# A change to a kernel

A Trainium2 kernel in raw Bass. Each change is traced through the code before it is run; then its result is given, and at the end why.

## The inputs

From the reference program:

~~~python
D_MODEL = 1024
BATCH = 1
SEQ = 1024
DEPTH = 1
HEAD_DIM = 64
N_SB_HEADS = 6
DIL_GROUPS = ((128, 1), (512, 4), (2048, 16))
HG = 2
N_DIL_HEADS = HG * len(DIL_GROUPS)
N_X_HEADS = 4
N_MEM = 256
D_FF = 2816
N_BUCKETS = 32
MAX_DISTANCE = 2048
Q_BLOCK = 128
EPS = 1e-6
N_BRANCH = 3
SB_W = N_SB_HEADS * HEAD_DIM
DIL_W = N_DIL_HEADS * HEAD_DIM
DIL_OUT_W = HG * HEAD_DIM
X_W = N_X_HEADS * HEAD_DIM
IN_COLS = 3 * SB_W + 3 * DIL_W + X_W + N_BRANCH * D_MODEL
kernel_name = "hybrid_gated_stickbreak_dilated_memory_macaron"
_drawn_inputs = setup_inputs
def setup_inputs(seed: int = 0) -> dict:
    key = jax.random.key(seed)
    ks = jax.random.split(key, 24)
    f32 = jnp.float32
    def w(k, shape, fan_in, mult=1.0):
        return jax.random.normal(k, shape, f32) * (mult * fan_in ** -0.5)
    def gain(k, shape):
        return 1.0 + 0.05 * jax.random.normal(k, shape, f32)
    return {
        "x": jax.random.normal(ks[0], (BATCH, SEQ, D_MODEL), f32),
        "mem": jax.random.normal(ks[1], (BATCH, N_MEM, D_MODEL), f32),
        "rel_bias": 0.2 * jax.random.normal(ks[2], (N_BUCKETS, N_DIL_HEADS), f32),
        "ffn1_norm": gain(ks[3], (DEPTH, D_MODEL)),
        "ffn1_w_gu": w(ks[4], (DEPTH, D_MODEL, 2 * D_FF), D_MODEL),
        "ffn1_w_down": w(ks[5], (DEPTH, D_FF, D_MODEL), D_FF),
        "mix_norm": gain(ks[6], (DEPTH, D_MODEL)),
        "mem_norm": gain(ks[7], (DEPTH, D_MODEL)),
        "w_in": w(ks[8], (DEPTH, D_MODEL, IN_COLS), D_MODEL),
        "w_mem_kv": w(ks[9], (DEPTH, D_MODEL, 2 * X_W), D_MODEL),
        "dil_q_gain": gain(ks[10], (DEPTH, HEAD_DIM)),
        "dil_k_gain": gain(ks[11], (DEPTH, HEAD_DIM)),
        "x_q_gain": gain(ks[12], (DEPTH, HEAD_DIM)),
        "x_k_gain": gain(ks[13], (DEPTH, HEAD_DIM)),
        "w_br_sb": w(ks[14], (DEPTH, SB_W, D_MODEL), SB_W),
        "w_br_dil": w(ks[15], (DEPTH, DIL_OUT_W, D_MODEL), DIL_OUT_W),
        "w_br_x": w(ks[16], (DEPTH, X_W, D_MODEL), X_W),
        "w_out": w(ks[17], (DEPTH, D_MODEL, D_MODEL), D_MODEL),
        "ffn2_norm": gain(ks[18], (DEPTH, D_MODEL)),
        "ffn2_w_gu": w(ks[19], (DEPTH, D_MODEL, 2 * D_FF), D_MODEL),
        "ffn2_w_down": w(ks[20], (DEPTH, D_FF, D_MODEL), D_FF),
    }
def setup_inputs(seed=0):
    import zlib
    import numpy as np
    out = dict(_drawn_inputs(seed))
    spreads = {}
    factors = {'rel_bias': 26.037,
     'ffn1_norm': 2.728,
     'mem_norm': 8.0,
     'dil_q_gain': 8.0,
     'dil_k_gain': 8.0,
     'x_q_gain': 8.0,
     'x_k_gain': 8.0,
     'ffn2_norm': 3.089}
    for name, (base, spread) in spreads.items():
        noise = np.random.default_rng([zlib.crc32(name.encode()), seed]).standard_normal(out[name].shape)
        drawn = base * np.exp(spread * noise) if base else spread * noise
        out[name] = jnp.asarray(drawn.astype(out[name].dtype))
    for name, factor in factors.items():
        out[name] = (out[name] * factor).astype(out[name].dtype)
    return out
~~~

## The kernel

This version passes the check below. Parts that the changes do not touch are left out, as marked.

~~~python
from contextlib import ExitStack
import numpy as np
import concourse.bass as bass
from concourse import mybir
P = 128
D = 1024
S = 1024
DT = D // P
FF = 2816
FT = FF // P
MEM = 256
MB = MEM // P
# ... lines 13 to 17 left out
GT = 2
NGRP = FT // GT
NRAW, NW = 2, 3
# ... lines 21 to 35 left out
MERGE = [(0, b) for b in range(3)] + [(1, b) for b in range(3)]
# ... lines 37 to 45 left out
def merge_free(m, b):
    c, pair = MERGE.index((m, b)), merge_pair(m, b)
    return max((i + 1 for i in range(c) if merge_pair(*MERGE[i]) == pair), default=0)
# ... lines 49 to 81 left out
    return proj_pair(n) if n >= PR_DIL else 3 if n < PR_SB else 2
PAIR_STEPS, SB_STEPS = 12, 36
def sb_step(s):
    p, i = divmod(s, PAIR_STEPS)
    c, j = (1, 7 - i) if i < 8 else (0, 11 - i)
    return p, c, j, max(j * P - 512 * c, 0)
def on_edge(s):
    return sb_step(s)[2] >= 4 * sb_step(s)[1]
def edges_before(s):
    return sum(on_edge(i) for i in range(s))
def chain_first(s):
    return s % PAIR_STEPS in (0, 8)
def chain_last(s):
    return s % PAIR_STEPS in (7, 11)
def chains_before(s):
    return sum(chain_last(i) for i in range(s))
BESIDE = 9
# ... lines 99 to 104 stand in the diff
    return half is not None and half // 2 % 3 == 2
def xq_at(s):
    return (s - 28) // 2 if s >= 28 and s % 2 == 0 else None
def is_qk(half):
    return half is not None and half < 12 and half // 2 % 3 < 2
def halves_before(half, kind):
    return sum(kind(i) for i in range(half))
def layer(nc, x, mem, weights, gains, head_gains, rel_bias, consts, onehot, out):
    ctx = ExitStack()
    with ctx:
        base = -(-nc.sbuf_base // 64) * 64
        def at(name, off, shape, dt=F32):
            return nc.alloc_sbuf_tensor_at(name, shape, dt, offset=base + off)
        def sem(name):
            return ctx.enter_context(nc.semaphore(name))
        K = 1024
        XT = 0
        HH, HL = 32 * K, 64 * K
        RAW = 96 * K
        WH, WL = RAW + 4 * K * NRAW, RAW + 4 * K * (NRAW + NW)
        MISC = WL + 4 * K * NW
        AR = MISC + 7936
        xT = at("xT", XT, [P, DT, S])
# ... lines 128 to 130 left out
        w_hi = at("w_hi", WH, [P, NW, 8, P], F32R)
        w_lo = at("w_lo", WL, [P, NW, 8, P], F32R)
        cst = at("cst", MISC, [P, 7, P])
        ident, _, _, ones, head_ones, sb_open, sb_shut = (cst[:, i, :] for i in range(7))
# ... lines 135 to 144 left out
        m_nat = at("m_nat", AR + 8 * K, [P, MB, D])
        m_sq = at("m_sq", AR + 44 * K, [P, D])
# ... lines 147 to 152 left out
        a_hi = at("a_hi", AR, [P, 2 * GT, S], F32R)
        a_lo = at("a_lo", AR + 16 * K, [P, 2 * GT, S], F32R)
# ... lines 155 to 178 left out
        sb_a = [at(f"sb_a{i}", o, [P, 2, 512])
                for i, o in enumerate((XT + 24 * K, XT + 28 * K, AR + 48 * K, AR + 52 * K, AR + 28 * K, AR + 32 * K))]
# ... lines 181 to 208 left out
        y_nat = at("y_nat", HH, [P, 8, D])
        ps = ctx.enter_context(nc.psum_tensor("ps", [P, 4, 1024], F32))
# ... lines 211 to 223 left out
        hi_done, split_done, unit_done = sem("hi_done"), sem("split_done"), sem("unit_done")
# ... lines 225 to 234 left out
        down_done, down_added = sem("down_done"), sem("down_added")
# ... lines 236 to 244 left out
        sb_kept, sb_tri, sb_added, sb_rest, sb_a_ready, sb_av, sb_o = (
            sem(f"sb_{n}") for n in ("kept", "tri", "added", "rest", "a_ready", "av", "o"))
        bs_done, bs_copied, bs_turned, bs_v, qk_hi_done, qk_done = (
            sem(n) for n in ("bs_done", "bs_copied", "bs_turned", "bs_v", "qk_hi_done", "qk_done"))
        xq_square, xq_sums, xq_kept, xq_ln, xq_rstd, xq_newton, xq_final = (
            sem(f"xq_{n}") for n in ("square", "sums", "kept", "ln", "rstd", "newton", "final"))
        d_z, d_biased, d_exp, d_turned, d_pT_ready, d_pv, d_taken, d_o = (
            sem(f"d_{n}") for n in ("z", "biased", "exp", "turned", "pT_ready", "pv", "taken", "o"))
        d_st_out, d_st_in, d_f_out, d_f_in = (sem(f"d_{n}") for n in ("st_out", "st_in", "f_out", "f_in"))
        d_lowest, d_gaps, d_weighed, d_dens, d_total, d_inverse, d_factor, d_mixed = (
            sem(f"d_{n}") for n in ("lowest", "gaps", "weighed", "dens", "total", "inverse", "factor", "mixed"))
        xa_z, xa_low, xa_exp, xa_rden, xa_prob = (
            sem(f"xa_{n}") for n in ("z", "low", "exp", "rden", "prob"))
        xa_turned, xa_pT, xa_pv, xa_o = (sem(f"xa_{n}") for n in ("turned", "pT", "pv", "o"))
        o_hi_done, o_split = sem("o_hi_done"), sem("o_split")
        mg_taken, gate_done, gated_sum = sem("mg_taken"), sem("gate_done"), sem("gated_sum")
        br_done = sem("br_done")
# ... lines 262 to 268 stand in the diff
        def at_turn(k, i, step=BODY):
            return k if i is None else step * i + k
        def o_tile(i):
            return o_sb[:, i, :] if i < 3 else o_dil[:, :] if i == 3 else o_x[:, i - 4, :]
        def merged_tile(m):
            return merged[:, (m + 4) % DT, :]
        def gate_tile(m, b):
            return gate1[:, b - 1, :] if m == 1 and b else gate[:, 3 if m == 1 else b, :]
        def v_dil(g):
            return d_v[:, g - 1] if g else d_v2
        def proj_dest(n):
            if n < 2:
                return mkT[:, n, :]
            if n < 4:
                return mv[:, :, (n - 2) * P:(n - 1) * P]
            if n < PR_DIL:
                return pr_x[n - PR_SB][:, :] if n < PR_SB + 2 else sb_v[0][:, :, :]
# ... lines 286 to 293 left out
            if s == SB_STEPS - 1:
                return sb_a_end
            return sb_a[s % 4 + (2 if s % 4 > 1 and s >= 2 * PAIR_STEPS else 0)]
        def carry(h):
            return ps[:, 2, 512 * h:512 * h + 512]
        sb_out_bank, beside_bank = ps[:, 3, 0:512], ps[:, 3, 512:1024]
        def xq_bank(q):
            return beside_bank if q < 3 else ps[:, 0, 0:512]
        def xq_sums_kept(q):
            return xq_kept_last[:] if q == 3 else xq_kept_sums[:, q % 2, :]
        def half_of(half):
            b, c = divmod(half, 2)
            return b, slice(512 * c, 512 * c + 512)
        def qk_tile(half, low):
            b, cols = half_of(half)
            return sb_qk[:, (1 + b // 3) % 2, 2 * (b % 3) + low, cols]
        def rests_before(s):
# ... lines 311 to 316 stand in the diff
            return a.rearrange("q (r e p) -> q p e r", r=4, e=2)
        def in_slots(a):
            return a.rearrange("q (r e p) -> q r e p", r=4, e=2)
        def is_residue(n):
            return n >= PR_DIL and ((n - PR_DIL) % 3 > 0 or n >= PR_DIL + 6)
        def d_block(n):
            return n % 2, n % 16 // 2, n >= 16
        def d_width(n):
            head, i, residue = d_block(n)
            return RES if residue else NAT if i else P
        def d_bias(n):
            head, i, residue = d_block(n)
            a = i % 2 * RES if residue else BIAS_W - d_width(n)
            return bias[:, head, a:a + d_width(n)]
        def d_stat(kind, n):
            head, i, residue = d_block(n)
            c = i % 2 * 4 + i // 2 if residue else i
# ... lines 334 to 339 left out
        def _(sp):
            sp.dma_start(x_nat[:, 0, 0:4], x[0:512, 0:P].rearrange("(b p) c -> p b c", p=P)).then_inc(x0_in, 16)
            sp.dma_start(raw[:, 0, 0:P], weights[0][:, 0:P]).then_inc(raw0_in, 16)
            sp.dma_start(x_nat[:, 0, 4:8], x[512:S, 0:P].rearrange("(b p) c -> p b c", p=P)).then_inc(x_in[0], 16)
            sp.dma_start(raw[:, 0, P:], weights[0][:, P:]).then_inc(raw_in[0], 16)
            for k in range(1, DT):
                sp.dma_start(x_nat[:, k], x[:, k * P:(k + 1) * P].rearrange("(b p) c -> p b c", p=P)).then_inc(x_in[k], 16)
                if k < NRAW:
                    sp.dma_start(raw[:, k, :], weights[k]).then_inc(raw_in[k], 16)
            sp.dma_start(m_nat[:], mem.rearrange("(b p) d -> p b d", p=P)).then_inc(mem_in, 16)
            sp.dma_start(cst[:, 1:7, :], consts[:, 1:7, :]).then_inc(cst_in, 16)
            sp.dma_start(hg_raw[:], head_gains).then_inc(hgain_in, 16)
            with sp.Fori(1, UNITS // NRAW) as i:
                for r in range(NRAW):
                    sp.wait_ge(split_done, NRAW * i + r - NRAW + 1)
                    sp.dma_start(raw[:, r, :], weights[bass.ds(NRAW * i + r, 1)].rearrange("a p n -> p (a n)")
                                 ).then_inc(raw_in[r], 16)
            for m in range(DT - 1):
# ... lines 358 to 368 stand in the diff
            def square_sums(r):
                for k in range(1, DT):
                    pool.wait_ge(sq_done, DT * r + k + 1)
                    if k > 1:
                        pool.wait_ge(acc_done, (DT - 1) * r + k - 1)
                    nc.gpsimd.tensor_tensor(acc[:], acc[:], sq[:, k % 2, :], ALU.add).then_inc(acc_done, 1)
                if r:
                    pool.wait_ge(acc_hi_done, r)
                    nc.gpsimd.tensor_tensor(acc_lo[:], acc[:], acc_hi[r][:].bitcast(F32), ALU.subtract).then_inc(acc_split, 1)
            square_sums(0)
            square_sums(1)
            def sb_mask(s):
                edge = slice(sb_step(s)[3], sb_step(s)[3] + P)
                l, z = sb_l[:, s % 2, :, edge], sb_weights_of(s)[:, :, edge]
                pool.wait_ge(sb_exp, s + 1)
                nc.gpsimd.tensor_tensor(l, l, sb_open.unsqueeze(1).to_broadcast([P, 2, P]), ALU.mult).then_inc(sb_exp_masked, 1)
                pool.wait_ge(sb_kept, s + 1)
# ... lines 386 to 391 left out
            for s in range(SB_STEPS):
                if on_edge(s):
                    sb_mask(s)
                if xq_at(s) is not None:
# ... lines 396 to 425 left out
        def _(act):
            def split_hi(k, i=None):
                if i is None and k >= UNITS:
# ... lines 429 to 431 left out
                nc.scalar.activation(w_hi[:, k % NW].rearrange("p a b -> p (a b)"), raw[:, k % NRAW, :],
                                     ACT.Copy).then_inc(hi_done, 1)
            def square(r, k):
                if k > 2:
                    act.wait_ge(acc_done, 7 * r + k - 2)
                nc.scalar.activation(sq[:, k % 2, :] if k else acc[:], xT[:, k, :], ACT.Square).then_inc(sq_done, 1)
# ... lines 438 to 440 left out
            def gain_hi(k, gain):
                nc.scalar.activation(h_hi[:, k, :], xT[:, k, :], ACT.Copy, scale=g32[:, gain, k:k + 1]).then_inc(h_hi_done, 1)
# ... lines 443 to 456 left out
            def ffn(f, u0):
# ... lines 458 to 461 left out
                with act.Fori(0, (NGRP - 1) // 2) as i:
# ... lines 463 to 470 left out
            def proj_square(n):
# ... lines 472 to 478 left out
                elif kind == "norm":
# ... lines 480 to 482 left out
                elif kind == "copy":
# ... lines 484 to 513 left out
            act.dma_start(ident, consts[:, 0, :]).then_inc(ident_in, 16)
# ... lines 515 to 521 left out
            for k in range(DT):
                if k == 0:
                    act.wait_ge(raw0_in, 16)
                    nc.scalar.activation(w_hi[:, 0, 0, :], raw[:, 0, 0:P], ACT.Copy).then_inc(w0_hi_done, 1)
                    act.wait_ge(x0_taken, 1)
                    nc.scalar.activation(h_hi[:, 0, 0:512], xT[:, 0, 0:512], ACT.Copy, scale=g32[:, 0, 0:1]).then_inc(h0_hi_done, 1)
                    act.wait_ge(xT_done, 1)
                    nc.scalar.activation(h_hi[:, 0, 512:S], xT[:, 0, 512:S], ACT.Copy, scale=g32[:, 0, 0:1]).then_inc(h_hi_done, 1)
                    act.wait_ge(raw_in[0], 16)
                    nc.scalar.activation(w_hi[:, 0, 1:DT, :].rearrange("p a b -> p (a b)"), raw[:, 0, P:], ACT.Copy).then_inc(hi_done, 1)
# ... lines 532 to 574 left out
            for k in range(DT):
                act.wait_ge(down_added, DT * (NGRP - 1) + k + 1)
# ... lines 577 to 582 left out
            act.dma_start(x_keep[:, :], xT[:, :, :].rearrange("p k s -> p (k s)")).then_inc(x_kept, 16)
# ... lines 584 to 606 left out
            def qk_hi(half):
                b, cols = half_of(half)
                act.wait_ge(bs_copied, half + 1)
                nc.scalar.activation(qk_tile(half, 0), pr_x[b % 3][:, cols], ACT.Copy).then_inc(qk_hi_done, 1)
            def xq_squares(q):
                b, cols = half_of(12 + q)
                act.wait_ge(bs_copied, 12 + q + 1)
                after(act, xq_sums, q - 1)
                nc.scalar.activation(xq_sq[:, (q + 1) % 2, :], x_q[:, b - 6, cols], ACT.Square).then_inc(xq_square, 1)
                nc.scalar.activation(xq_sq_hi[:, (q + 1) % 2, :], x_q[:, b - 6, cols], ACT.Square).then_inc(xq_square_hi, 1)
            def xq_factor(q):
                cols = half_of(q)[1]
                act.wait_ge(xq_kept, q + 1)
                after(act, xq_final, q - 1)
                nc.scalar.activation(pr_x[1][:, cols], xq_sums_kept(q), ACT.Ln, bias=eps_h[:, 0:1]).then_inc(xq_ln, 1)
                act.wait_ge(xq_ln, q + 1)
                nc.scalar.activation(pr_x[1][:, cols], pr_x[1][:, cols], ACT.Exp, scale=-0.5).then_inc(xq_rstd, 1)
                act.wait_ge(xq_rstd, 2 * q + 1)
                nc.scalar.activation(pr_x[0][:, cols], pr_x[1][:, cols], ACT.Square).then_inc(xq_rstd, 1)
# ... lines 626 to 629 left out
            for s in range(SB_STEPS):
# ... lines 631 to 638 left out
                if xq_at(s + 2) is not None and s + 2 < SB_STEPS:
# ... lines 640 to 715 left out
            act.preload_act_table_set("natural_log_exp_and_others")
            for m in range(DT):
                split_hi(U_OUT + m + AHEAD)
                if m < DT - 1:
                    act.wait_ge(x_added, m + 1)
                    square(2, m)
            for k in range(DT):
                if k < DT - 1:
                    act.wait_ge(out_read, k + 1)
                else:
                    act.wait_ge(x_added, DT)
                    square(2, DT - 1)
                gain_hi(k, 2)
            sums_hi(2)
            rstd(2)
            ffn(1, U_FFN2)
            for m in range(DT - 1):
# ... lines 733 to 742 stand in the diff
            def split_lo(k, i=None):
                if i is None and k >= UNITS:
                    return
                dve.wait_ge(hi_done, at_turn(k, i) + 1)
                nc.vector.tensor_tensor(w_lo[:, k % NW].rearrange("p a b -> p (a b)"), raw[:, k % NRAW, :],
                                        w_hi[:, k % NW].rearrange("p a b -> p (a b)").bitcast(F32),
                                        ALU.subtract).then_inc(split_done, 1)
            def gain_lo(r, k, gain):
                dve.wait_ge(h_hi_done, DT * r + k + 1)
                nc.vector.scalar_tensor_tensor(out=h_lo[:, k, :], in0=xT[:, k, :], scalar=g32[:, gain, k:k + 1],
                                               in1=h_hi[:, k, :].bitcast(F32), op0=ALU.mult, op1=ALU.subtract
                                               ).then_inc(h_ready, 1)
            def newton_rstd(r, between=None):
                dve.wait_ge(rstd_done, 2 * r + 2)
                nc.vector.scalar_tensor_tensor(out=sq[:, 0, :], in0=ps[:, 3, :], scalar=D * EPS, in1=sq[:, 0, :],
                                               op0=ALU.add, op1=ALU.mult).then_inc(newton, 1)
                if between:
# ... lines 760 to 776 left out
            def glu_tile(k, t, slot, i=None, between=None):
# ... lines 778 to 781 left out
                glu_product(t, slot, i, between)
            def glu_product(t, slot, i=None, between=None):
# ... lines 784 to 788 left out
                nc.vector.tensor_copy(a_hi[:, slot, :], glu[:, t % 2, :]).then_inc(a_hi_done, 1)
# ... lines 790 to 792 left out
                nc.vector.tensor_tensor(a_lo[:, slot, :], glu[:, t % 2, :], a_hi[:, slot, :].bitcast(F32),
                                        ALU.subtract).then_inc(a_ready, 1)
            def add_tile(g, k, m, i=None):
# ... lines 796 to 799 left out
                nc.vector.tensor_tensor(xT[:, m, :], xT[:, m, :], ps[:, 2 + m % 2, :], ALU.add).then_inc(down_added, 1)
# ... lines 801 to 806 left out
                        finish(m)
                split_lo(k + AHEAD, i)
            def ffn(f, u0, finish=None):
                t0, g0, u1 = FT * f, NGRP * f, u0 + 2 * GT
                if f:
                    for q in range(GT):
                        glu_tile(u0 + 2 * q + 1, t0 + q, q)
                with dve.Fori(0, (NGRP - 1) // 2) as i:
                    for half in range(2):
                        k = u1 + 3 * GT * half
                        g, last = g0 + half, k + 3 * GT - 1
                        for q in range(GT):
                            glu_tile(k + 2 * q + 1, t0 + GT * (1 + half) + q, GT * (1 - half) + q, i,
                                     (lambda: add_tile(g, last, 0, i)) if q == GT - 1 else None)
                        add_down(g, last, 1, i)
                if not f:
                    add_down(g0 + NGRP - 1, u0 + FFN_UNITS - 1, finish=finish)
# ... lines 824 to 836 stand in the diff
                pr_sq, pr_rs, pr_vT = pr_mem if n < PR_SB else pr_x
                dve.wait_ge(unit_done, proj_unit(n) + 1)
                src = ps[:, proj_pair(n), proj_from(n):proj_from(n) + w]
                if kind == "turn":
                    after(dve, pr_aux, aux_before(n))
                to = pr_vT[:, 0:w] if kind == "turn" else proj_dest(n)
                if is_residue(n):
                    nc.vector.tensor_tensor(in_slots(to), by_residue(src), by_residue(rB[:]), ALU.mult).then_inc(pr_copied, 1)
                elif n < PR_SB:
                    nc.vector.tensor_copy(to, src).then_inc(pr_copied, 1)
                elif n == PR_SB:
                    nc.vector.scalar_tensor_tensor(out=to, in0=src, scalar=HD ** -0.5, in1=rB[:],
                                                   op0=ALU.mult, op1=ALU.mult).then_inc(pr_copied, 1)
                else:
                    nc.vector.tensor_tensor(to, src, rB[:], ALU.mult).then_inc(pr_copied, 1)
            def proj_final(n):
                kind, w = PROJ[n]
# ... lines 854 to 870 left out
                elif kind == "turn":
# ... lines 872 to 885 left out
            nc.vector.memset(eps_d[:], D * EPS).then_inc(consts_ready, 1)
# ... lines 887 to 889 left out
            nc.vector.tensor_scalar(g32[:], g_raw[:], float(D) ** 0.5, None, ALU.mult).then_inc(gains_ready, 1)
            dve.wait_ge(gains_ready, 1)
            def take_x(k):
                dve.wait_ge(x_turned, k + 1)
                nc.vector.tensor_copy(xT[:, k, :], ps[:, 2 + k % 2, :]).then_inc(xT_done, 1)
            dve.wait_ge(x0_turned, 1)
            nc.vector.tensor_copy(xT[:, 0, 0:512], ps[:, 2, 0:512]).then_inc(x0_taken, 1)
            dve.wait_ge(x_turned, 1)
            nc.vector.tensor_copy(xT[:, 0, 512:S], ps[:, 2, 512:1024]).then_inc(xT_done, 1)
# ... lines 899 to 965 left out
            def sb_softplus(s, ahead=None, between=None):
# ... lines 967 to 979 left out
                elif s >= 2:
# ... lines 981 to 996 left out
            def beside_copy(half):
                b, cols = half_of(half)
# ... lines 999 to 1002 left out
                to = x_q[:, b - 6, cols] if b in (6, 7) else pr_x[b % 3][:, cols]
                if b < 6 and b % 3 == 0:
                    nc.vector.scalar_tensor_tensor(out=to, in0=beside_bank, scalar=HD ** -0.5, in1=rB[:, cols],
                                                   op0=ALU.mult, op1=ALU.mult).then_inc(bs_copied, 1)
                else:
                    nc.vector.tensor_tensor(to, beside_bank, rB[:, cols], ALU.mult).then_inc(bs_copied, 1)
            def qk_lo(half):
                b, cols = half_of(half)
                dve.wait_ge(qk_hi_done, 2 + halves_before(half + 1, is_qk))
                nc.vector.tensor_tensor(qk_tile(half, 1), pr_x[b % 3][:, cols], qk_tile(half, 0).bitcast(F32),
                                        ALU.subtract).then_inc(qk_done, 1)
            def v_out(half):
                b, cols = half_of(half)
                c = half % 2
                dve.wait_ge(bs_turned, halves_before(half + 1, is_v))
                to = sb_v[(1 + b // 3) % 2] if b < 6 else v_dil(0)
                nc.vector.tensor_copy(to[:, 4 * c:4 * c + 4, :],
# ... lines 1020 to 1025 left out
            def xq_scale(q):
                t, cols = half_of(q)
                sq, rs = pr_x[0][:, cols], pr_x[1][:, cols]
# ... lines 1029 to 1031 left out
                nc.vector.scalar_tensor_tensor(out=x_q[:, t, cols], in0=x_q[:, t, cols], scalar=hg[:, 2:3], in1=rs,
# ... lines 1033 to 1036 left out
                nc.vector.tensor_tensor(x_q[:, t, cols], x_q[:, t, cols], sq, ALU.mult).then_inc(xq_final, 1)
# ... lines 1038 to 1041 left out
            for s in range(SB_STEPS):
                if s and s != 2:
                    sb_add(s - 1)
                if half_done(s) is not None:
# ... lines 1046 to 1057 left out
                elif is_v(half_done(s)) and xq_at(s) is None:
# ... lines 1059 to 1074 left out
            for n in range(9):
# ... lines 1076 to 1089 left out
                if n < 8:
                    pair, quarter = divmod(n, 4)
                    dve.wait_ge(xa_pv, n + 1)
                    nc.vector.tensor_copy(o_x[:, pair, 256 * quarter:256 * quarter + 256], bank(2)[:, 0:256]).then_inc(xa_o, 1)
# ... lines 1094 to 1104 left out
            def d_take(q):
                src, to = d_group(q)
                dve.wait_ge(d_pv, 8 * q + 8)
                nc.vector.tensor_copy(to, src).then_inc(d_taken, 1)
# ... lines 1109 to 1161 left out
            def gate_branch(m, b):
# ... lines 1163 to 1167 left out
                to = merged_tile(m) if b == 0 else gate_tile(m, b)
                nc.vector.tensor_tensor(to, gate_tile(m, b), ps[:, merge_pair(m, 3 + b), :], ALU.mult).then_inc(mg_taken, 1)
# ... lines 1170 to 1178 left out
            for at_, i in enumerate((0, 1, 2, 4, 5)):
# ... lines 1180 to 1191 left out
            for m in range(2, DT):
# ... lines 1193 to 1196 left out
                for i, b in enumerate(BR_TURN):
# ... lines 1198 to 1205 left out
            for m in range(DT):
# ... lines 1207 to 1213 left out
                nc.vector.tensor_tensor(xT[:, m, :], x_back[:, m, :], ps[:, 3 - m % 2, :], ALU.add).then_inc(x_added, 1)
# ... lines 1215 to 1219 left out
        def _(pe):
            def mm(o, a, b, start, stop):
                return pe.matmul(o, a, b, start=start, stop=stop, skip_group_check=True)
            def product(pair, slot, hi, lo, width, tiles=DT, w0=0, there=None, k0=0, k1=None, read=None, to=0):
                halves = [(c, min(c + 512, width)) for c in range(0, width, 512)]
                for k in range(k0, tiles if k1 is None else k1):
# ... lines 1226 to 1228 left out
                    for c, d in halves:
                        mm(ps[:, pair, to + c:to + d], w_hi[:, slot, w0 + k, :], hi(k)[:, c:d], first, False)
                        mm(ps[:, pair, to + c:to + d], w_hi[:, slot, w0 + k, :], lo(k)[:, c:d], False, False)
                    for c, d in halves:
                        last = mm(ps[:, pair, to + c:to + d], w_lo[:, slot, w0 + k, :], hi(k)[:, c:d], False, final)
                    if read is not None and k < tiles - 1:
                        last.then_inc(read, 1)
                return last
            def high_high(pair, slot, k):
                for c in (0, 512):
                    mm(ps[:, pair, c:c + 512], w_hi[:, slot, k, :], h_hi[:, k, c:c + 512], k == 0, False)
            def rest_high(pair, slot, k, final=False):
                for c in (0, 512):
                    last = mm(ps[:, pair, c:c + 512], w_lo[:, slot, k, :], h_hi[:, k, c:c + 512], False, final)
                return last
            def high_rest(pair, slot, k, final=False):
                for c in (0, 512):
                    last = mm(ps[:, pair, c:c + 512], w_hi[:, slot, k, :], h_lo[:, k, c:c + 512], False, final)
                return last
            def streamed(pair, slot, hi_done_of, lo_done_of, base):
                for k in range(DT + 2):
                    if k < DT:
                        pe.wait_ge(hi_done_of, base + k + 1)
                        high_high(pair, slot, k)
                        rest_high(pair, slot, k)
                    if k >= 2:
                        pe.wait_ge(lo_done_of, base + k - 1)
                        last = high_rest(pair, slot, k - 2, k == DT + 1)
# ... lines 1257 to 1261 left out
            def gate_or_up(part, k, t, i=None):
                pe.wait_ge(split_done, at_turn(k, i) + 1)
                after(pe, (gate_scaled, up_scaled)[part], at_turn(t, i, 2 * GT))
                product(part, k % NW, hh, hl, S).then_inc(unit_done, 1)
            def gate_or_up_part(part, k, t, k0, k1):
                if k0 == 0:
                    pe.wait_ge(hi_done, k + 1)
                    after(pe, (gate_scaled, up_scaled)[part], t)
                for j in range(k0, k1):
                    high_high(part, k % NW, j)
                    high_rest(part, k % NW, j)
                if k0 == 0:
                    pe.wait_ge(split_done, k + 1)
                for j in range(k0, k1):
                    last = rest_high(part, k % NW, j, j == DT - 1)
# ... lines 1277 to 1287 left out
            def down(g, k, slot, i=None, finish=None):
                def whole(m, q, within=None):
                    s, pair = (k + q) % NW, 2 + m % 2
                    for c in (0, 512):
                        if c and within:
                            within()
                        mm(ps[:, pair, c:c + 512], w_hi[:, s, m, :], a_hi[:, slot + q, c:c + 512], q == 0, False)
                        mm(ps[:, pair, c:c + 512], w_hi[:, s, m, :], a_lo[:, slot + q, c:c + 512], False, False)
                    for c in (0, 512):
                        last = mm(ps[:, pair, c:c + 512], w_lo[:, s, m, :], a_hi[:, slot + q, c:c + 512], False, q == GT - 1)
                    return last
                pe.wait_ge(split_done, at_turn(k, i) + (GT if i is not None else 1))
                pe.wait_ge(a_ready, at_turn(GT * g, i, 2 * GT) + GT)
                if g == 0:
                    pe.wait_ge(toe_kept, 2)
                if i is None:
                    for m in range(2):
                        pe.wait_ge(down_added, DT * g + m - 1)
                        whole(m, 0)
                    pe.wait_ge(split_done, k + GT)
                    for m in range(2):
                        whole(m, 1).then_inc(down_done, 1)
                        if finish:
                            finish(m)
                for m in range(0 if i is not None else 2, DT):
                    pair = 2 + m % 2
# ... lines 1314 to 1328 stand in the diff
                    within = (lambda: finish(m)) if finish and m == DT - 2 else None
                    for q in range(GT):
                        last = whole(m, q, within if q == GT - 1 else None)
                    if m < DT - 1:
                        last.then_inc(down_done, 1)
                    else:
                        last.then_inc(unit_done, GT)
                    if finish and not within:
                        finish(m)
            def ffn(f, u0, r, finish=None):
                t0, g0, u1 = FT * f, NGRP * f, u0 + 2 * GT
                if f:
                    gate_up(u0, t0, between=lambda: norm_sum(r))
                    for q in range(1, GT):
                        gate_up(u0 + 2 * q, t0 + q)
                with pe.Fori(0, (NGRP - 1) // 2) as i:
                    for half in range(2):
# ... lines 1346 to 1349 left out
                down(g0 + NGRP - 1, u0 + FFN_UNITS - GT, 0, finish=finish)
            def norm_sum(r):
# ... lines 1352 to 1354 left out
                elif r == 1:
                    pe.wait_ge(down_added, DT * NGRP)
# ... lines 1357 to 1360 left out
                for c in (0, 512):
                    if r:
                        mm(ps[:, 3, c:c + 512], ones_r[:], acc_hi[r][:, c:c + 512], True, False)
                        last = mm(ps[:, 3, c:c + 512], ones_r[:], acc_lo[:, c:c + 512], False, True)
                    else:
                        last = mm(ps[:, 3, c:c + 512], ones_r[:].bitcast(F32), acc[:, c:c + 512], True, True)
                last.then_inc(ss_done, 1)
            def proj(n, hi, lo, there=None, k0=0, k1=DT):
# ... lines 1369 to 1384 left out
                last = product(proj_pair(n), proj_unit(n) % NW, hi, lo, w, there=there, k0=k0, k1=k1, to=proj_from(n))
                if k1 == DT:
                    last.then_inc(unit_done, 1)
            def proj_aux(n):
                kind, w = PROJ[n]
                pr_sq, pr_rs, pr_vT = pr_mem if n < PR_SB else pr_x
                i, a, to = count_before(("norm",), n), aux_before(n), aux_pair(n)
                if kind == "norm" and n >= PR_DIL:
                    pe.wait_ge(pr_sq_split, kept_before(n) + 1)
                    for c in (0, 512):
                        mm(ps[:, to, c:c + 512], head_r[:], sq_hi[:, c:c + 512], True, False)
                        last = mm(ps[:, to, c:c + 512], head_r[:], sq_lo[:, c:c + 512], False, True)
# ... lines 1397 to 1400 left out
                elif kind == "turn":
# ... lines 1402 to 1404 left out
                if kind == "norm":
                    for c in range(0, w, 512):
                        d = min(w, c + 512)
                        last = mm(ps[:, to, c:d], head_r[:].bitcast(F32), pr_sq[:, c:d], True, True)
                    last.then_inc(pr_aux, 1)
                elif kind == "turn":
                    for b in range(w // P):
                        last = pe.transpose(ps[:, to, b * P:(b + 1) * P], pr_vT[:, b * P:(b + 1) * P], ident)
                    last.then_inc(pr_aux, 1)
            def turn_x(k):
                pe.wait_ge(x_in[k], 16)
                after(pe, xT_done, k - 1)
                for b in range(8):
                    last = pe.transpose(ps[:, 2 + k % 2, b * P:(b + 1) * P], x_nat[:, k, b, :], ident)
# ... lines 1419 to 1421 left out
            for b in range(4):
                last = pe.transpose(ps[:, 2, b * P:(b + 1) * P], x_nat[:, 0, b, :], ident)
            last.then_inc(x0_turned, 1)
            pe.wait_ge(x_in[0], 16)
            for b in range(4, 8):
                last = pe.transpose(ps[:, 2, b * P:(b + 1) * P], x_nat[:, 0, b, :], ident)
# ... lines 1428 to 1430 left out
            mm(ps[:, 0, 0:512], w_hi[:, 0, 0, :], h_hi[:, 0, 0:512], True, False)
            for k in range(DT):
                pe.wait_ge(h_hi_done, k + 1)
                if k == 0:
                    mm(ps[:, 0, 512:1024], w_hi[:, 0, 0, :], h_hi[:, 0, 512:S], True, False)
# ... lines 1436 to 1440 left out
                elif k + 2 == DT:
                    pe.wait_ge(m_scaled, MB)
                    pe.wait_ge(xT_done, DT)
                    for c in range(DT):
                        for b in range(MB):
                            last = pe.transpose(ps[:, 2 + c // 4, (c % 4) * MEM + b * P:(c % 4) * MEM + (b + 1) * P],
                                                m_nat[:, b, c * P:(c + 1) * P], ident)
# ... lines 1448 to 1454 left out
                else:
                    for part in range(2):
                        high_high(part, part, k)
                    for part in range(2):
                        rest_high(part, part, k)
                    pe.wait_ge(h_ready, k)
                    for part in range(2):
                        high_rest(part, part, k - 1)
            pe.wait_ge(h_ready, DT)
            for part in range(2):
                high_rest(part, part, DT - 1, True).then_inc(unit_done, 1)
# ... lines 1466 to 1486 left out
            for g, _, _, w, c in TOE_KINDS:
                last = mm(ps[0:2, 2 + c // 1024, c % 1024:c % 1024 + w], rel[:, 2 * g:2 * g + 2], oh[:, c:c + w], True, True)
            last.then_inc(toe_done, 1)
            ffn(0, U_LOOP1 - 2 * GT, 0)
            def sb_scores(s):
# ... lines 1492 to 1495 left out
                for i, (k, q) in enumerate(((2, 0), (2, 1), (3, 0))):
                    for h in range(2):
                        r = h * HD
                        last = mm(ps[:, s % 2, 512 * h + a:512 * h + 512], sb_qk[r:r + HD, p % 2, k, j * P:(j + 1) * P],
                                  sb_qk[r:r + HD, p % 2, q, 512 * c + a:512 * c + 512], i == 0, i == 2)
                last.then_inc(sb_z, 1)
            def sb_within(s):
# ... lines 1503 to 1506 left out
                for h in range(2):
                    mm(carry(h)[:, a:], tri[:, 0, :], sp_hi[:, s % 2, h, a:], chain_first(s), False)
                pe.wait_ge(sb_lo, s + 1)
                for h in range(2):
                    last = mm(carry(h)[:, a:], tri[:, 0, :], sp_lo[:, s % 2, h, a:], False, True)
                last.then_inc(sb_tri, 1)
            def sb_carry(s):
# ... lines 1514 to 1517 left out
                for part in (sp_hi, sp_lo):
                    for h in range(2):
                        last = mm(carry(h)[:, a:], tri[:, 1, :], part[:, s % 2, h, a:], False, True)
                last.then_inc(sb_rest, 1)
            def sb_values(s):
# ... lines 1523 to 1528 left out
                for h in range(2):
                    r = h * HD
                    last = mm(sb_out_bank[r:r + HD, a:], sb_v[p % 2][:, j, r:r + HD], sb_weights_of(s)[:, h, a:], chain_first(s), j == 0)
                last.then_inc(sb_av, 1)
            def beside(half, k0, k1):
                b, cols = half_of(half)
                u = beside_unit(b)
                if k0 == 0:
# ... lines 1537 to 1541 left out
                    if xq_at(2 * half) is not None:
                        pe.wait_ge(xq_kept, xq_at(2 * half) + 1)
                for k in range(k0, k1):
                    mm(beside_bank, w_hi[:, u % NW, k, :], hh(k)[:, cols], k == 0, False)
                    mm(beside_bank, w_hi[:, u % NW, k, :], hl(k)[:, cols], False, False)
                    last = mm(beside_bank, w_lo[:, u % NW, k, :], hh(k)[:, cols], False, k == DT - 1)
                if k == DT - 1:
                    last.then_inc(unit_done if half % 2 else bs_done, 1)
            def v_turn(half):
                c = half % 2
                pe.wait_ge(bs_copied, half + 1)
                for b in range(4):
                    last = pe.transpose(beside_bank[:, b * P:(b + 1) * P], pr_x[2][:, 512 * c + b * P:512 * c + (b + 1) * P], ident)
                last.then_inc(bs_turned, 1)
            def xq_sum(q):
# ... lines 1557 to 1562 left out
                mm(xq_bank(q), head_r[:], xq_sq_hi[:, (q + 1) % 2, :], True, False)
                mm(xq_bank(q), head_r[:], xq_sq_lo[:, (q + 1) % 2, :], False, True).then_inc(xq_sums, 1)
# ... lines 1565 to 1569 left out
            def x_scores(n):
                pair, quarter = divmod(n, 4)
# ... lines 1572 to 1574 left out
                for b in (0, 2, 1, 3):
                    r, q0 = b // 2 * HD, (2 * quarter + b % 2) * P
                    last = mm(ps[:, 0, b * MEM:(b + 1) * MEM], x_q[r:r + HD, pair, q0:q0 + P], mkT[r:r + HD, pair, :], True, True)
# ... lines 1578 to 1584 left out
            for s in range(SB_STEPS):
# ... lines 1586 to 1599 left out
                if xq_at(s) is not None:
# ... lines 1601 to 1612 left out
            def x_turn(n):
# ... lines 1614 to 1616 left out
                for mb in range(MB):
                    for b in range(4):
                        last = pe.transpose(ps[:, 1, mb * 512 + b * P:mb * 512 + (b + 1) * P], x_p[:, b, mb * P:(mb + 1) * P], ident)
                    last.then_inc(xa_turned, 1)
            def x_values(n):
                for mb in range(MB):
                    pe.wait_ge(xa_pT, 2 * n + mb + 1)
                    for head in range(2):
                        r, c = head * HD, n // 4 * P + head * HD
                        last = mm(bank(2)[r:r + HD, 0:256], mv[:, mb, c:c + HD], x_pT[:, mb, 256 * head:256 * head + 256],
                                  mb == 0, mb == MB - 1)
                last.then_inc(xa_pv, 1)
            def d_scores(n):
                _, i, residue = d_block(n)
                own, other = slice(i * P, (i + 1) * P), slice(i // 2 * 2 * P, (i // 2 * 2 + 2) * P)
                after(pe, d_biased, n)
                for head in range(2):
                    r = head * HD
                    if residue:
                        mm(bank(head)[:, 0:P], d_qk[r:r + HD, 2, own], d_qk[r:r + HD, 5, own], True, True)
                    else:
                        mm(bank(head)[:, 0:d_width(n)], d_qk[r:r + HD, 0, own],
                           d_qk[r:r + HD, 3, max(i - 1, 0) * P:(i + 1) * P], True, True).then_inc(d_z, 1)
                if residue:
                    for head in range(2):
                        r = head * HD
                        mm(bank(head)[:, P:RES], d_qk[r:r + HD, 1, own], d_qk[r:r + HD, 4, other], True, True).then_inc(d_z, 1)
# ... lines 1644 to 1670 left out
            def d_turn(n):
                pe.wait_ge(d_exp, n + 1)
                after(pe, d_pT_ready, n - 1)
                for i in range(d_width(n) // P):
                    last = pe.transpose(bank(2 + n % 2)[:, i * P:(i + 1) * P], d_p[:, n % 3, i * P:(i + 1) * P], ident)
                last.then_inc(d_turned, 1)
            def d_values(n):
# ... lines 1678 to 1682 left out
                for j, (g, kb) in enumerate(held):
                    for head in range(2):
                        r = head * HD
                        last = mm(ps[r:r + HD, 3, i * P:(i + 1) * P], v_dil(g)[:, kb, r:r + HD],
# ... lines 1687 to 1727 left out
            pe.wait_ge(d_biased, DN)
            gate_part(1, 1)
            pe.wait_ge(d_pT_ready, DN)
            gate_part(1, 2)
            branches(0)
            branches(1)
            for m in range(2, DT):
                for b in range(3):
                    gate_part(m, b)
                branches(m)
            for m in range(DT):
                u = U_OUT + m
                pe.wait_ge(split_done, u + 1)
                if m >= 2:
                    pe.wait_ge(x_added, m - 1)
                if m == 0:
                    last = streamed(3, u % NW, mg_hi_done, mg_split, 0)
# ... lines 1745 to 1762 stand in the diff
        return dist
    f = np.float32
    large = exact + int(f(np.log(f(dist) / f(exact))) / f(np.log(farthest / exact)) * f(exact))
    return min(large, last)
def bias_onehot():
    t = np.zeros((33, TOE), np.float32)
    for g, zero, step, width, begin in TOE_KINDS:
        w, d = DIL[g]
        for y in range(width):
            dist = zero + step * (P - 1 - y)
            ok = 0 <= dist <= w and dist % d == 0
            t[t5_bucket(dist) if ok else 32, begin + y] = 1.0
    return t
def constants():
    i, j = np.arange(P)[:, None], np.arange(P)[None, :]
    one = np.ones((P, P))
    tiles = [i == j, -1.0 * (i >= j), -1.0 * (i < j), one, i // HD == j // HD, i < j, NEG * (i >= j)]
# ... lines 1780 to 1783 left out
def swiglu_units(w_gu, w_down):
# ... lines 1785 to 1789 left out
    for g in range(1, NGRP):
        units += gu(g) + down(g - 1)
    return units + down(NGRP - 1)
# ... lines 1793 to 1806 left out
def kernel(**inputs):
# ... lines 1808 to 1825 left out
    out = nc.dram_tensor("out_0", (S, D), F32, kind="ExternalOutput").ap()
    layer(nc, *args, out)
    r = _run(nc, [arrays], core_ids=[0])
    return r.results[0]["out_0"].reshape(1, S, D)
~~~

## The check

Each version is built for the chip and then run in the instruction-level simulator with its race detector on. The run must end, and the outputs must be finite and agree with the reference within bounds. A version can fail by a data race, a semaphore race, a deadlock, NaN or inf, wrong values, a read of memory that it has not written, or a refusal by the build. The simulator fills memory that was never written with NaN and refuses most reads of bytes that still belong to an earlier tile. The race detector takes semaphore waits and drains, with what follows from them, as order. Queue order serves between TensorE's matmuls and transposes, except in the row-tile case below; on another engine it does not order a compute instruction's write after an earlier compute instruction's read, whatever the distance. It also counts as data races, when nothing orders them, two engines on one PSUM bank and 32-partition quadrant, reads included; two matmuls from different row tiles of one tiling mode into one bank and quadrant; and two Pool instructions in which different Q7 cores both read or both write the same 16 partitions, the cores being counted from each operand's start partition. A wait on an engine's compute instruction covers its earlier compute instructions. Most reads of SBUF or PSUM bytes last written under another tensor's name are refused, padding included.

## Change 1, to the kernel above

~~~diff
--- before.py
+++ after.py
@@ -99,6 +99,7 @@
 assert 4 * BESIDE == SB_STEPS
 def beside_unit(b):
     return U_SB + 3 + b
+LAST_PARTS = ((0, 4), (4, 6), (6, 8))
 def half_done(s):
     return s // 2 - 1 if s % 2 == 0 and s else None
 def is_v(half):
@@ -262,7 +263,7 @@
         mg_hi_done, mg_split, out_read = sem("mg_hi_done"), sem("mg_split"), sem("out_read")
         x_added = sem("x_added")
         y_turned, y_ready, y_out = sem("y_turned"), sem("y_ready"), sem("y_out")
-        early_half = sem("early_half")
+        early_parts = sem("early_parts")
         def after(eng, s, value):
             if not isinstance(value, int) or value > 0:
                 eng.wait_ge(s, value)
@@ -311,6 +312,10 @@
             return s - chains_before(s)
         def bank(i):
             return ps[:, i // 2, (i % 2) * 512:(i % 2) * 512 + 512]
+        def last_sums(part):
+            return (ps[:, 3, 0:512], ps[:, 3, 512:768], ps[:, 2, 0:256])[part]
+        def last_turned(part):
+            return (ps[:, 1, 0:512], ps[:, 1, 512:768], ps[:, 2, 512:768])[part]
         def by_residue(a):
             return a.rearrange("q (p e r) -> q r e p", e=2, r=4)
         def from_residue(a):
@@ -358,11 +363,11 @@
                 sp.wait_ge(y_ready, m + 1)
                 sp.dma_start(out[:, m * P:(m + 1) * P].rearrange("(b p) c -> p b c", p=P),
                              y_nat[:, :, m * P:(m + 1) * P]).then_inc(y_out, 16)
-            for half in range(2):
-                sp.wait_ge(y_ready, DT + half)
-                sp.dma_start(out[half * 512:half * 512 + 512, D - P:D].rearrange("(b p) c -> p b c", p=P),
-                             y_nat[:, 4 * half:4 * half + 4, D - P:D]).then_inc(y_out, 16)
-            sp.wait_ge(y_out, 16 * (DT + 1))
+            for part, (b0, b1) in enumerate(LAST_PARTS):
+                sp.wait_ge(y_ready, DT + part)
+                sp.dma_start(out[b0 * P:b1 * P, D - P:D].rearrange("(b p) c -> p b c", p=P),
+                             y_nat[:, b0:b1, D - P:D]).then_inc(y_out, 16)
+            sp.wait_ge(y_out, 16 * (DT - 1 + len(LAST_PARTS)))
         @block.gpsimd
         def _(pool):
             pool.dma_start(rel[0:32, :], rel_bias).then_inc(rel_in, 16)
@@ -733,10 +738,10 @@
                 act.wait_ge(y_turned, m + 1)
                 nc.scalar.activation(y_nat[:, :, m * P:(m + 1) * P], ps[:, m % 2, :].rearrange("p (b c) -> p b c", c=P),
                                      ACT.Copy).then_inc(y_ready, 1)
-            for half in range(2):
-                act.wait_ge(y_turned, DT + half)
-                nc.scalar.activation(y_nat[:, 4 * half:4 * half + 4, D - P:D],
-                                     ps[:, (DT - 1) % 2, 512 * half:512 * half + 512].rearrange("p (b c) -> p b c", c=P),
+            for part, (b0, b1) in enumerate(LAST_PARTS):
+                act.wait_ge(y_turned, DT + part)
+                nc.scalar.activation(y_nat[:, b0:b1, D - P:D],
+                                     last_turned(part).rearrange("p (b c) -> p b c", c=P),
                                      ACT.Copy).then_inc(y_ready, 1)
         @block.vector
         def _(dve):
@@ -824,13 +829,13 @@
                     return
                 for m in range(DT - 1):
                     add_tile(g0 + NGRP - 1, u0 + FFN_UNITS - 1, m)
-                for half in range(2):
-                    cols = slice(512 * half, 512 * half + 512)
-                    if half:
+                for part, (b0, b1) in enumerate(LAST_PARTS):
+                    cols = slice(b0 * P, b1 * P)
+                    if b1 == 8:
                         dve.wait_ge(unit_done, UNITS)
                     else:
-                        dve.wait_ge(early_half, 1)
-                    nc.vector.tensor_tensor(xT[:, DT - 1, cols], xT[:, DT - 1, cols], ps[:, 2 + (DT - 1) % 2, cols],
+                        dve.wait_ge(early_parts, part + 1)
+                    nc.vector.tensor_tensor(xT[:, DT - 1, cols], xT[:, DT - 1, cols], last_sums(part),
                                             ALU.add).then_inc(down_added, 1)
             def proj_copy(n):
                 kind, w = PROJ[n]
@@ -1314,15 +1319,19 @@
                     if m >= 2 or i is None:
                         pe.wait_ge(down_added, at_turn(DT * g, i, 2 * DT) + m - 1)
                     if finish and m == DT - 1:
-                        for c in (0, 512):
+                        for part, (b0, b1) in enumerate(LAST_PARTS):
+                            cols, to = slice(b0 * P, b1 * P), last_sums(part)
                             for q in range(GT):
                                 s = (k + q) % NW
-                                mm(ps[:, pair, c:c + 512], w_hi[:, s, m, :], a_hi[:, slot + q, c:c + 512], q == 0, False)
-                                mm(ps[:, pair, c:c + 512], w_hi[:, s, m, :], a_lo[:, slot + q, c:c + 512], False, False)
-                                last = mm(ps[:, pair, c:c + 512], w_lo[:, s, m, :], a_hi[:, slot + q, c:c + 512], False, q == GT - 1)
-                            if c == 0:
-                                last.then_inc(early_half, 1)
+                                mm(to, w_hi[:, s, m, :], a_hi[:, slot + q, cols], q == 0, False)
+                                mm(to, w_hi[:, s, m, :], a_lo[:, slot + q, cols], False, False)
+                                last = mm(to, w_lo[:, s, m, :], a_hi[:, slot + q, cols], False, q == GT - 1)
+                            if b0 == 0:
+                                last.then_inc(early_parts, 1)
                                 finish(m)
+                            elif b1 < 8:
+                                last.then_inc(early_parts, 1)
+                                y_turn(m, 0)
                             else:
                                 last.then_inc(unit_done, GT)
                         return
@@ -1745,18 +1754,20 @@
                 else:
                     last = product(3 - m % 2, u % NW, hh, hl, S, read=out_read if m == DT - 1 else None)
                 last.then_inc(unit_done, 1)
-            def y_turn(m, b0=0, b1=8):
+            def y_turn(m, part=None):
+                b0, b1 = (0, 8) if part is None else LAST_PARTS[part]
                 if m >= 2:
                     pe.wait_ge(y_ready, m - 1)
                 else:
                     pe.wait_ge(glu_done, 2 * FT)
-                pe.wait_ge(down_added, DT * (2 * NGRP - 1) + m + 1 + b0 // 4)
+                pe.wait_ge(down_added, DT * (2 * NGRP - 1) + m + 1 + (part or 0))
+                to = ps[:, m % 2, :] if part is None else last_turned(part)
                 for b in range(b0, b1):
-                    last = pe.transpose(ps[:, m % 2, b * P:(b + 1) * P], xT[:, m, b * P:(b + 1) * P], ident)
+                    last = pe.transpose(to[:, (b - b0) * P:(b - b0 + 1) * P], xT[:, m, b * P:(b + 1) * P], ident)
                 last.then_inc(y_turned, 1)
             ffn(1, U_FFN2, 2, lambda m: y_turn(m - 1) if m else None)
-            y_turn(DT - 1, 0, 4)
-            y_turn(DT - 1, 4, 8)
+            y_turn(DT - 1, 1)
+            y_turn(DT - 1, 2)
 def t5_bucket(dist):
     exact, last, farthest = 16, 31, 2048
     if dist < exact:
~~~

### Trace

1. The hunks, in order.
- `LAST_PARTS = ((0, 4), (4, 6), (6, 8))`: new module constant, three runs of 128-column blocks.
- `early_half` becomes `early_parts`; the semaphore count does not change.
- `last_sums`, `last_turned`: new PSUM views. Numbering 2 KiB banks as 2*pair + half, the sums lie in banks 6, 7 (256 columns) and 4 (256 columns). The transposes lie in banks 2, 3 (256) and 5 (256).
- SP: three output DMAs for the last column tile, waits on `y_ready`, and the final `y_out` count.
- ACT: three copies from `last_turned` into `y_nat`, with waits on `y_turned`.
- DVE: three adds into `xT[:, 7]`, waiting on `early_parts` or `unit_done`.
- PE `down`: the last tile goes in three parts, with `y_turn(m, 0)` after part 1.
- PE `y_turn`: takes a part, a new target and a new `down_added` count; the tail calls are parts 1 and 2.

2. PE order near the end. Let B = DT * (2 * NGRP - 1), which is also DT * g for g = 2*NGRP-1. After tiles 0 and 1 the calls are `finish(0)` (nothing) and `finish(1)` = y_turn(0). Tile 2 is followed by y_turn(1), and so on. Tile 6 has y_turn(5) inside it, between its two 512-column chunks of the last q. Tile 7 starts with `pe.wait_ge(down_added, ... + m - 1)`, which is B+6, so the sums of tiles 0 to 5 have been taken. Then comes part 0 into bank 6, `early_parts` = 1, y_turn(6), part 1 into bank 7, `early_parts` = 2, y_turn(7, 0), part 2 into bank 4, `unit_done` += 2, y_turn(7, 1) and y_turn(7, 2).

3. Are banks 6 and 7 free for parts 0 and 1? Pair 3 last held tile 5. Its add raises `down_added` to B+6, awaited before part 0. When DVE reads part 0 in bank 6, PE writes pair 0 (y_turn(6)) or bank 7. No shared bank arises, because the split at column 512 is a bank edge.

4. Is bank 4 free for part 2? It held the first half of tile 6's sum. The printed wait at the tile's head covers only tile 5. y_turn(6) then waits for `down_added` of B+6+1 = B+7, the add of tile 6. y_turn(7, 0) waits for B+8. Both precede part 2 in PE's queue, so the read of bank 4 is finished. DVE may be reading part 1 in bank 7 meanwhile, another bank.

5. Accumulation in the narrow parts. With GT = 2, q = 0 opens with `q == 0` true on the w_hi by a_hi product, followed by five products without start. The Trainium skill's PSUM page says a first matmul clears the bits of its whole 2 KiB bank in the quadrants it writes. Could that hurt a live group? Part 1 opens bank 7 and part 2 opens bank 4, while part 0 is closed in bank 6. No other group is open in those banks. Each output is 256 or 512 fp32 columns inside one bank. Destination width equals that of `a_hi[:, slot + q, cols]`: 512, 256, 256. Product terms match the former code.

6. Where do the transposes go? y_turn(7, 0) writes bank 2 and waits `y_ready` >= 6. ACT's sixth copy is tile 5, the last reader of pair 1, so banks 2 and 3 are free. y_turn(7, 1) writes bank 3, covered by the same wait, while ACT may be reading bank 2. y_turn(7, 2) writes bank 5. That bank held tile 6's second half, read by DVE before B+7, and ACT has no unfinished work there by then. ACT may be reading bank 3 at that time. In the old layout both halves of pair 1 were the targets; here three distinct banks stop PE from waiting on ACT between parts.

7. Could a transpose into bank 5 overlap DVE reading bank 4? Different banks, and y_turn(7, 2) also waits for B+10, after that read.

8. The `down_added` counts by hand. DVE's seven `add_tile` calls reach B+7. Part 0 gives B+8, part 1 B+9, part 2 B+10. y_turn waits B + 7 + 1 + part, giving B+8, B+9, B+10. Each transpose reads `xT[:, 7, b*P:...]` for b in 0..3, 4..5, 6..7, exactly the columns of the finished add. The next add writes disjoint columns, so a read and a write of xT do not meet.

9. DVE waits. Part 0: b1 = 4, `early_parts` >= 1. Part 1: b1 = 6, >= 2. Part 2: b1 = 8, `unit_done` >= UNITS, reached by the unchanged increment of GT after part 2. Both semaphores are raised by PE alone in its order, so no different increment can satisfy a wait. The old name has no use left in any printed line.

10. Does any wait close a cycle? y_turn(7, 0) needs DVE's part 0, which needs `early_parts` = 1, raised before it in the queue. It needs ACT's copy of tile 5, which needs `y_turned` = 6 from y_turn(5), inside tile 6. y_turn(7, 1) needs DVE's part 1, already enabled by 2. y_turn(7, 2) needs `unit_done`, raised before both. No cycle appears.

11. ACT and SP counts. `y_turned` becomes 7 after y_turn(6), then 8, 9, 10; ACT waits DT + part, the same three values. `last_turned(part)` is 512, 256, 256 wide, so the rearrangement gives 4, 2, 2 blocks and matches `y_nat[:, b0:b1, D - P:D]`. The transposes use `(b - b0) * P` inside `to`: for part 1 columns 0 and 128, so blocks 4 and 5 land first and second. `y_ready` becomes 8, 9, 10 and SP waits for those. The DMAs cover rows 0:512, 512:768, 768:1024. Increments of `y_out` total 16 * (7 + 3) = 160, and the final wait is 16 * (8 - 1 + 3) = 160. Only the full sum is awaited, which suits the page's rule about DMAs sharing a semaphore.

12. Python names. `down` calls `y_turn`, defined later in the same PE function. ffn(0) passes no `finish`, so the branch is not taken before the definition; ffn(1) is called after it. `part or 0` handles None, and whole tiles keep the pair `ps[:, m % 2, :]`. The `return` follows all three parts. Operands stay fp32 or F32R with their earlier engines, and GpSimd and DMA do not touch PSUM.

13. Weighing. The riskiest new access is part 2's matmul into bank 4, which tile 6's sum occupied; y_turn(6)'s `pe.wait_ge(down_added, ...)` of B+7 closes it. The second is the transpose into bank 5, closed by the same count. The unseen body of `add_tile`'s waits is unchanged and serves tiles 0 to 6 as before. Nothing printed leaves a race, a miscount or a wrong column, so the forecast is that the version passes.

Verdict before the run: it passes the check (chance of passing: 95 in 100).

### Result

The version passed the check. It also gave the right result on a Trainium2 chip.

## Why change 1 passed

A near version failed with a data race:

~~~text
PsumBankConflict: PSUM bank conflict (core 0): DVE READ(ps) and the earlier PE WRITE(ps) both use PSUM bank 7, partitions 0-31, and nothing orders them: the earlier instruction is PE instruction #10347 and engine DVE is only synchronized with PE instructions through #10337.
Prior Instruction I-10350 :  PE Matmult out=[dt.float32@ps_set+3840:[[4096, 128], [1, 256]]] in=[dt.float32r@a_hi_71_set+1792:[[4096, 128], [1, 256]], dt.float32r@w_lo_54_set+896:[[3072, 128], [1, 128]]] start_tensor_calc=False stop_tensor_calc=True tile_size=(128, 128) tile_position=(0, 0)  update:S[unit_done]+=2
[cut]
~~~

From that version to this one (the hunks that bear on the fault; 2 others are left out):

~~~diff
--- before.py
+++ after.py
@@ -313,4 +313,8 @@
         def bank(i):
             return ps[:, i // 2, (i % 2) * 512:(i % 2) * 512 + 512]
+        def last_sums(part):
+            return (ps[:, 3, 0:512], ps[:, 3, 512:768], ps[:, 2, 0:256])[part]
+        def last_turned(part):
+            return (ps[:, 1, 0:512], ps[:, 1, 512:768], ps[:, 2, 512:768])[part]
         def by_residue(a):
             return a.rearrange("q (p e r) -> q r e p", e=2, r=4)
@@ -832,5 +836,5 @@
                     else:
                         dve.wait_ge(early_parts, part + 1)
-                    nc.vector.tensor_tensor(xT[:, DT - 1, cols], xT[:, DT - 1, cols], ps[:, 2 + (DT - 1) % 2, cols],
+                    nc.vector.tensor_tensor(xT[:, DT - 1, cols], xT[:, DT - 1, cols], last_sums(part),
                                             ALU.add).then_inc(down_added, 1)
             def proj_copy(n):
@@ -1316,11 +1320,11 @@
                         pe.wait_ge(down_added, at_turn(DT * g, i, 2 * DT) + m - 1)
                     if finish and m == DT - 1:
-                        for b0, b1 in LAST_PARTS:
-                            cols = slice(b0 * P, b1 * P)
+                        for part, (b0, b1) in enumerate(LAST_PARTS):
+                            cols, to = slice(b0 * P, b1 * P), last_sums(part)
                             for q in range(GT):
                                 s = (k + q) % NW
-                                mm(ps[:, pair, cols], w_hi[:, s, m, :], a_hi[:, slot + q, cols], q == 0, False)
-                                mm(ps[:, pair, cols], w_hi[:, s, m, :], a_lo[:, slot + q, cols], False, False)
-                                last = mm(ps[:, pair, cols], w_lo[:, s, m, :], a_hi[:, slot + q, cols], False, q == GT - 1)
+                                mm(to, w_hi[:, s, m, :], a_hi[:, slot + q, cols], q == 0, False)
+                                mm(to, w_hi[:, s, m, :], a_lo[:, slot + q, cols], False, False)
+                                last = mm(to, w_lo[:, s, m, :], a_hi[:, slot + q, cols], False, q == GT - 1)
                             if b0 == 0:
                                 last.then_inc(early_parts, 1)
~~~

The weak place is the last column tile's second half, now cut into parts 1 and 2. DVE adds part 1 as soon as `early_parts` reaches 2, while PE goes on to part 2. Before part 2, PE has only awaited `down_added` up to part 0's add, in `y_turn(m, 0)`. Nothing orders part 2 after DVE's read of part 1.

What keeps it right is the third entry of `last_sums`, `ps[:, 2, 0:256]`. Part 1 stays in bank 7 and part 2 goes to bank 4. Tile 6 used bank 4 last, and `y_turn(6)` waits for its add before part 2 starts.

The near version wrote `ps[:, pair, cols]`, so both parts lay in bank 7 at different columns. Its message names the write at `ps_set+3840`, which is 3 * 1024 + 768, 256 columns wide, with `S[unit_done]+=2`: part 2. The DVE read is not printed in full, but it is part 1's, through `ps[:, 2 + (DT - 1) % 2, cols]`: part 0's read lies in bank 6, and part 2's waits for `unit_done`, which this very write raises. The numbers agree: from #10337, part 1's last matmul, the four transposes of `y_turn(m, 0)` and the six matmuls of part 2 lead to #10347.

The deciding rule is in the message and in the check: two engines must not be on one bank and quadrant when nothing orders them; the skill's PSUM page says that they must not be there at once, even at disjoint columns. The page measured this on trn2. The near version was not run on a chip.

The trace in hindsight. The forecast was right. Step 4 decided it: part 2 goes to bank 4 while "DVE may be reading part 1 in bank 7 meanwhile, another bank", and the last reader of bank 4 is covered by the wait for B+7 in `y_turn(6)`. Recounted: tile 7's head waits for B+6, `y_turn(6)` for B+7, the three parts for B+8, B+9 and B+10; `y_out` reaches 160 on both sides. Step 13's trust in the waits inside `add_tile` rests on left-out lines, and step 9's total for UNITS on unprinted constants. The run settles both for the simulator, and the chip run gave the right result.

To carry over. When a PSUM result is cut into smaller parts so that one engine reads a part while TensorE computes the next, check that each pair in flight lies in different banks, and that each bank's previous reader is covered by a wait. Disjoint columns are not enough.
